# A change to a kernel

A Trainium2 kernel in raw Bass. Each change is traced through the code before it is run; then its result is given, and at the end why.

## The inputs

From the reference program:

~~~python
D_MODEL = 1024
BATCH = 1
SEQ = 256
DEPTH = 2
N_MIXERS = 2
N_A = (DEPTH + 1) // 2
N_B = DEPTH // 2
D_FF = 2816
LRU_WIDTH = D_MODEL
LRU_HEADS = 16
LRU_HEAD_DIM = LRU_WIDTH // LRU_HEADS
LRU_C = 8.0
CONV_WIDTH = 4
SG_WIDTH = D_MODEL
SG_HEADS = 8
SG_HEAD_DIM = SG_WIDTH // SG_HEADS
CHUNK = 128
NORM_EPS = 1e-6
N_META = 16
ATT_HEAD_DIM = 64
ATT_HEADS = D_MODEL // ATT_HEAD_DIM
ATT_KV_HEADS = ATT_HEADS // 8
ATT_WIDTH = ATT_HEADS * ATT_HEAD_DIM
ATT_KV_WIDTH = ATT_KV_HEADS * ATT_HEAD_DIM
WINDOW = 128
ATT_BLOCK = 128
ROT_DIM = ATT_HEAD_DIM // 4
ROPE_THETA = 500000.0
M_HEADS = 4
M_V_DIM = D_MODEL // M_HEADS
M_QK_DIM = M_V_DIM // 2
M_WIDTH = M_HEADS * M_V_DIM
M_QK_WIDTH = M_HEADS * M_QK_DIM
CHUNK_2 = 64
CONV_K = 4
MIX_WIDTH = ATT_WIDTH + M_WIDTH
SPLIT_SIZES = (ATT_WIDTH, ATT_KV_WIDTH, ATT_KV_WIDTH, ATT_WIDTH,
               M_QK_WIDTH, M_QK_WIDTH, M_WIDTH, M_HEADS, M_HEADS, M_WIDTH, M_WIDTH)
IN_WIDTH = sum(SPLIT_SIZES)
EPS = 1e-6
def setup_inputs(seed=0):
    out = dict(first_inputs(seed))
    for name, value in second_inputs(seed + 1).items():
        if name != "x":
            out[name + "_2"] = value
    return out
def setup_inputs(seed=0):
    import zlib
    import numpy as np
    out = dict(_drawn_inputs(seed))
    spreads = {}
    factors = {'rec_gate_a_b': 8.0,
     'rec_gate_x_b': 8.0,
     'sg_v_norm': 3.509,
     'norm_g_2': 8.0,
     'attn_q_norm_g_2': 8.0,
     'attn_k_norm_g_2': 8.0,
     'attn_sink_2': 8.0,
     'mlstm_conv_b_2': 46.096,
     'mlstm_b_i_2': 64.0,
     'mlstm_out_norm_g_2': 8.0}
    for name, (base, spread) in spreads.items():
        noise = np.random.default_rng([zlib.crc32(name.encode()), seed]).standard_normal(out[name].shape)
        drawn = base * np.exp(spread * noise) if base else spread * noise
        out[name] = __import__('jax').numpy.asarray(drawn.astype(out[name].dtype))
    for name, factor in factors.items():
        out[name] = (out[name] * factor).astype(out[name].dtype)
    return out
~~~

## The kernel

This version passes the check below. Parts that the changes do not touch are left out, as marked.

~~~python
import numpy as np
import concourse.bass as bass
from concourse import mybir
from contextlib import ExitStack
P = 128
D = 1024
NC8 = D // P
SEQ = 256
META = 16
L = META + SEQ
FF = 2816
NF = FF // P
DEPTH = 2
KU = 4
CU = 256
RING = 4
LEAD = 3
EPS = 1e-6
NEG = -1e30
BIG = 1e30
ATT_H, DH, M_H, QK_D = 16, 64, 4, 128
# ... lines 22 to 24 left out
AW = 3 * P
LT = [(0, 128), (128, 256), (256, 272)]
NT = len(LT)
TAIL = 16
FULL = 80
VZ = 5 * DH
NR = 2 * (NC8 + 1)
# ... lines 32 to 38 stand in the diff
    CONST_AT[_n] = _at
    _at += _w
CONST_ALL = _at
def constants():
    c = {n: np.zeros((P, w), np.float32) for n, w in CONST_W.items()}
# ... lines 44 to 48 left out
    c["amask"][:, :P] = NEG * hidden(i[:, None], i[None])
    c["amask"][:, P:] = NEG * hidden(P + i[:, None], np.arange(2 * P)[None])
    c["tmask"][:] = NEG * hidden(2 * P + i[:, None] % TAIL, np.arange(L)[None])
    c["mmask"][:] = BIG * (i[None] < i[:, None])
    half = ROT // 2
    for h0 in (0, DH):
# ... lines 55 to 62 stand in the diff
    for h0 in (0, DH):
# ... lines 64 to 72 stand in the diff
    [("ffn1_norm", 16), ("ffn2_norm", 16), ("mix_norm", 16), ("final_norm", 8), ("rec_conv_w", 32), ("rec_conv_b", 8),
     ("rec_gate_a_b", 8), ("rec_gate_x_b", 8), ("rec_lambda", 8), ("sg_v_norm", 8)],
    [("norm_g_2", 16), ("mlstm_conv_w_2", 64), ("mlstm_conv_b_2", 16), ("mlstm_out_norm_g_2", 16),
# ... lines 76 to 84 left out
        ub, pb = len(units), len(pairs)
# ... lines 86 to 114 left out
UNITS, PAIRS, PHASES = plan()
STREAM = ("kv", "mif", "aq", "mqk", "mv", "mo", "ag", "mg")
STREAM_UNITS = sum(2 * PHASES[n + "0"][2] for n in STREAM)
# ... lines 118 to 128 stand in the diff
for _v, _u in enumerate(sorted([*range(18, 35), *DOUBLE])):
    VISITS[_u].append(("att", _v))
assert _v == len(ITEMS) + 2
VISITS[24].append(("silu", 6))
VISITS[25].append(("silu", 7))
for _c in range(8):
# ... lines 135 to 142 left out
def build_stack(nc: bass.Bass, consts, x, ffn1_norm, ffn1_w_in, ffn1_w_out, mix_norm, ffn2_norm, ffn2_w_in, ffn2_w_out,
# ... lines 144 to 149 left out
    MUL, ADD, SUB, MAX, MIN = ALU.mult, ALU.add, ALU.subtract, ALU.max, ALU.min
# ... lines 151 to 154 left out
    with ExitStack() as ctx:
        def sb(name, shape, dt=fp32):
            return ctx.enter_context(nc.sbuf_tensor(name, shape, dt))
        def sem(name):
            return ctx.enter_context(nc.semaphore(name))
# ... lines 160 to 164 left out
        x_hi = sb("x_hi", [P, NC8 * L], fp32r)
        x_lo = sb("x_lo", [P, NC8 * L], fp32r)
        y_hi = sb("y_hi", [P, NF * SEQ], fp32r)
        y_lo = sb("y_lo", [P, NF * SEQ], fp32r)
        con = sb("con", [P, CONST_ALL])
        ones = sb("ones", [P, P])
# ... lines 171 to 177 stand in the diff
        eps_sq = sb("eps_sq", [P, 1])
        final_g = sb("final_g", [P, NC8])
        root_of_eps = sb("root_of_eps", [P, 1])
        work = sb("work", [P, WORK_SLOTS * L])
        pre = sb("pre", [P, 2, L + 3])
        bank = [ctx.enter_context(nc.psum_tensor(f"bank{i}", [P, 512], fp32)) for i in range(8)]
        def cst(name, rows=P):
            return con[0:rows, CONST_AT[name]:CONST_AT[name] + CONST_W[name]]
        ident, tri = cst("ident"), cst("tri")
# ... lines 187 to 189 left out
        at = [0]
        def region(slots, width=L):
            o = at[0]
            at[0] += slots * width
            assert at[0] <= WORK_SLOTS * L, at[0]
            return work[:, o:o + slots * width].rearrange("p (c n) -> p c n", n=width)
# ... lines 196 to 203 left out
        at[0] = mixer_at
# ... lines 205 to 207 left out
        at[0] = 0
# ... lines 209 to 211 left out
        k_att, k_swap, v_att = region(1)[:, 0], region(1)[:, 0], region(1)[:, 0]
# ... lines 213 to 215 left out
        score = region(2, MW)
        norm_at = at[0]
        norms = region(4, NT * NR)
        pt = region(2, AW)
        own_at = at[0]
        va_z = region(3, VZ)
# ... lines 222 to 227 stand in the diff
        att_s = region(12, 4)
        g_row = region(6)
        g_tok = region(3, 8)
        den_s = region(8, 4)
        s_b = work[:, own_at:own_at + L]
        diag = work[:, own_at + L:own_at + L + 3 * P].rearrange("p (c n) -> p c n", n=P)
        k_up = cos_g
# ... lines 235 to 247 left out
        neg_tail = sb("neg_tail", [P, 2 * DEPTH])
# ... lines 249 to 253 left out
        w_loaded = [sem(f"w_loaded{i}") for i in range(RING)]
        hi_made = sem("hi_made")
        lo_made = sem("lo_made")
        unit_done = sem("unit_done")
        first_done = sem("first_done")
        tile_read = sem("tile_read")
        act_hi = sem("act_hi")
        act_ready = sem("act_ready")
        act_new = sem("act_new")
        silu_done, gate_scaled = sem("silu_done"), sem("gate_scaled")
        meta_loaded, meta_t, meta_read, padded = (sem(n) for n in ("meta_loaded", "meta_t", "meta_read", "padded"))
        par_loaded, con_loaded, x_loaded, blk_loaded, sg_loaded, first_par = (
            sem(n) for n in ("par_loaded", "con_loaded", "x_loaded", "blk_loaded", "sg_loaded", "first_par"))
        ones_set, zero_set, cleared = sem("ones_set"), sem("zero_set"), sem("cleared")
        par_t, par_ready, xt_done, xt_read = sem("par_t"), sem("par_ready"), sem("xt_done"), sem("xt_read")
        sq_done, last_sq, sum_done, rms_done = sem("sq_done"), sem("last_sq"), sem("sum_done"), sem("rms_done")
        pool_ch, dch, ach = sem("pool_ch"), sem("dch"), sem("ach")
        meta_x, meta_hi, fin_sq, fin_sum, final_r, h_final = (
            sem(n) for n in ("meta_x", "meta_hi", "fin_sq", "fin_sum", "final_r", "h_final"))
        decay_e, decay_v = sem("decay_e"), sem("decay_v")
        conv_new, gates_mm, gates_sig, gated_in, ax_new, a2_new, mult2, mult_new = (
            sem(n) for n in ("conv_new", "gates_mm", "gates_sig", "gated_in", "ax_new", "a2_new", "mult2", "mult_new"))
        rec_gelu, rec_bx, scanned = sem("rec_gelu"), sem("rec_bx"), sem("scanned")
# ... lines 277 to 284 stand in the diff
        s_mm, s_max, s_exp, s_rec, s_prob0, s_prob = (
            sem(n) for n in ("s_mm", "s_max", "s_exp", "s_rec", "s_prob0", "s_prob"))
        s_tr, s_pt, s_pv, s_out = sem("s_tr"), sem("s_pt"), sem("s_pv"), sem("s_out")
        g_nx, g_e, g_cm, g_exp = sem("g_nx"), sem("g_e"), sem("g_cm"), sem("g_exp")
        tap0, conv2_new, qk_tanh, qk_new, mt_tr, mt_read = (
            sem(n) for n in ("tap0", "conv2_new", "qk_tanh", "qk_new", "mt_tr", "mt_read"))
        m_bc, m_qk, m_arg_new, m_exp_new, m_pt_new = (
            sem(n) for n in ("m_bc", "m_qk", "m_arg_new", "m_exp_new", "m_pt_new"))
        m_num, m_sq, m_den, m_ms, ms_read = sem("m_num"), sem("m_sq"), sem("m_den"), sem("m_ms"), sem("ms_read")
        m_diag, m_bb, m_sb, m_hm = sem("m_diag"), sem("m_bb"), sem("m_sb"), sem("m_hm")
        gate_act, ot_tr, stored = sem("gate_act"), sem("ot_tr"), sem("stored")
        ot_read = [sem(f"ot_read{g}") for g in range(4)]
# ... lines 297 to 301 left out
        for name, k in [("x_in01", 8), ("y_out01", NF), ("x_rec_b", 8), ("y_rec_out", 8), ("x_in02", 8), ("y_out02", NF),
                        ("x_in11", 8), ("y_out11", NF), ("x_sg_b", 8), ("y_sg_out", 8), ("x_in12", 8), ("y_out12", NF),
                        ("x_kv0", 8), ("y_proj0", 16), ("x_kv1", 8), ("y_proj1", 16)]:
            SPLITS[name] = cnt
# ... lines 306 to 311 stand in the diff
            sp.dma_start(con[:, 0:P], consts[:, 0:P]).then_inc(con_loaded, 16)
            t, r, k = PAR["ffn1_norm"]
            sp.dma_start(par_rows[r:r + k, t, :], ffn1_norm.rearrange("l (c p) -> (l c) p", p=P)).then_inc(first_par, 16)
# ... lines 315 to 345 left out
            for l in range(DEPTH):
                heads = attn_sink_2[l].rearrange("(g c e) -> g e c", g=2, e=2)
                for g in range(2):
                    for e in range(2):
                        src = heads[g, e].rearrange("(c o) -> c o", o=1).broadcast_to((4, TAIL))
                        dst = sink_tail[e * DH:(e + 1) * DH, 2 * l + g:2 * l + g + 1]
# ... lines 352 to 373 left out
            def gate_up(name):
# ... lines 375 to 378 left out
                def turn(i):
                    for j in range(4):
                        U = ub + j
                        wait = U - RING + 1 + 4 * i
                        load(U, cols[j % 2, j // 2, i], None if isinstance(i, int) and wait <= 0 else wait)
# ... lines 384 to 416 left out
        _c = [0] * RING
# ... lines 418 to 422 left out
        def _(pe):
            mm = nc.tensor.matmul
# ... lines 425 to 578 left out
            tr = nc.tensor.transpose
            def rows_of(g, pb):
                c0, n, ts = OUT_GROUPS[g]
                pe.wait_ge(tile_read, 2 * pb + c0 + n)
# ... lines 583 to 591 left out
            for l in range(DEPTH):
                I0 = len(ITEMS) * l
                def turn(c):
                    n = 9 * l + c
                    if c == 0:
# ... lines 597 to 632 stand in the diff
                    for t, (a, b) in enumerate(LT):
                        for w, r in enumerate((3, 5)):
                            at = 3 * P + 8 * t + 4 * w
                            i_ = tr(bank[5][0:b - a, at:at + 4], g_row[0:4, r, a:b], ident[0:4, 0:4])
                    i_.then_inc(kx_mm, 1)
                def att(v):
# ... lines 639 to 697 left out
                def ml(hd, stage):
# ... lines 699 to 713 left out
                    if stage == 1:
# ... lines 715 to 720 left out
                        for w in range(2):
                            for t, (a, b) in enumerate(LT):
                                at = (2 * hd + w) * P
                                mm(bank[6 + w][:, a:L], mvt[:, t, at:at + P], m_pt[:, MOFF[t]:MOFF[t] + L - a],
                                   start=t == 0, stop=t == 2)
                        for j, (ja, jb) in enumerate(LT):
                            for t, (a, b) in enumerate(LT[:j + 1]):
                                at = MOFF[t] + ja - a
# ... lines 729 to 741 left out
                    if stage == 3:
                        pe.wait_ge(m_diag, n + 1)
                        if hd < M_H - 1:
                            pe.wait_ge(m_pt_new, n + 2)
                        for j, (a, b) in enumerate(LT):
# ... lines 747 to 753 stand in the diff
                    if l == 0 and u[0] == 1:
                        pe.wait_ge(fin_sum, 1)
                        mm(bank[5][:, 0:L], ones[:, :], fin_sum_t, start=True, stop=False)
                        mm(bank[5][:, 0:L], epsc[:, 0:1].broadcast_to((P, P)), sumsq[:, 0:L], start=False,
                           stop=True).then_inc(sum_done, 1)
                        mm(bank[4][:, META:L], ones[:, :], sumsq[:, META:L], start=True, stop=True).then_inc(sum_done, 1)
# ... lines 760 to 776 left out
                             after=visits, tiles=1 if ph == "mif" else 2, wide_x=narrow, mid=mid)
# ... lines 778 to 788 left out
        def _(act):
# ... lines 790 to 816 left out
            def gate_turn(pb, ub, i, first=None):
# ... lines 818 to 827 left out
                for m in range(2):
                    act.wait_ge(tile_read, 2 * pb + 2 + m + 1 + o4)
                    if isinstance(i, int):
                        dst = xview(y_hi, 2 * i + m, SEQ)
                    else:
                        dst = y_hi[:, bass.ds(i * (2 * SEQ) + m * SEQ, SEQ)]
# ... lines 834 to 871 left out
            def gates(cs):
                for c in cs:
                    act.wait_ge(gates_mm, c + 1)
                    for k, (dst, b) in enumerate(((rec_a, "rec_gate_a_b"), (rec_g, "rec_gate_x_b"))):
                        activation(dst[:, c, :], bank[4 + c % 4][:, k * SEQ:(k + 1) * SEQ], ACT.Sigmoid,
                                   bias=pcol(b, c)).then_inc(gates_sig, 1)
# ... lines 878 to 939 left out
            for p in range(4):
                ahead(pb + p)
                if p == 0:
                    act.wait_ge(sg_sum, 1)
                    activation(sg_r[:, 0, :], bank[4][:, 0:2], ACT.Sqrt, scale=1.0 / D, bias=epsc[:, 0:1]).then_inc(sg_rms, 1)
# ... lines 945 to 948 left out
                for m in range(2):
                    c = 2 * p + m
                    act.wait_ge(tile_read, 2 * pb + c + 1)
# ... lines 952 to 957 left out
            def final_split(c):
                if c == 0:
                    act.wait_ge(meta_x, 1)
                    nc.scalar.copy(x_hi[:, :].rearrange("p (k n) -> p k n", n=L)[:, :, 0:META],
                                   meta_t_x.rearrange("p (k n) -> p k n", n=META)).then_inc(meta_hi, 1)
                activation(x_hi[:, c * L + META:(c + 1) * L], h[:, c, META:L], ACT.Copy,
                           scale=final_g[:, c:c + 1]).then_inc(act_hi, 1)
                activation(mv[:, c, META:L], h[:, c, META:L], ACT.Square, scale=pcol("final_norm", c)).then_inc(fin_sq, 1)
            out_phase("out12", None, split=final_split)
# ... lines 967 to 972 stand in the diff
                    act.wait_ge(tile_read, 2 * PHASES[f"kv{l}"][1] + 1 if c == 0 else 2 * PHASES[f"aq{l}"][1] + c)
                    if n >= 2:
                        act.wait_ge(turn_mm, n - 1)
# ... lines 976 to 989 stand in the diff
                        n = I0 + v - 2
                        act.wait_ge(s_tr, n + 1)
                        if v >= 4:
                            act.wait_ge(s_pv, n - 1)
                        dst = pt[:, v % 2, :]
# ... lines 995 to 1000 left out
                    if v < len(ITEMS):
# ... lines 1002 to 1004 left out
                        act.wait_ge(s_max, n + 1)
                        if v >= 2:
                            act.wait_ge(s_tr, n - 1)
                        s, pr = score[:, i, :], prob[:, i, :]
                        nm, den, es = att_s[:, 3 * i + 1, :], att_s[:, 3 * i + 2, :], att_s[:, 6 + i, :]
                        sink = sink_tail[:, 2 * l + g:2 * l + g + 1] if hd is None else sinks[:, l * ATT_H + hd:l * ATT_H + hd + 1]
# ... lines 1011 to 1017 stand in the diff
                                            accum_out=den[:, 1:2])
                        i_.then_inc(s_exp, 1)
                def silu(c):
# ... lines 1021 to 1023 left out
                    activation(gate_t[:, c % 2, :], qk[:, c, :], ACT.Tanh, scale=0.5).then_inc(qk_tanh, 1)
                def mvt_chunk(c):
                    act.wait_ge(mt_tr, NC8 * l + c + 1)
                    nc.scalar.copy(mvt[:, 0:2, c * P:(c + 1) * P], bank[6][:, 0:2 * P].rearrange("p (t n) -> p t n", n=P))
                    nc.scalar.copy(mvt[0:TAIL, 2, c * P:(c + 1) * P], bank[6][0:TAIL, 2 * P:3 * P]).then_inc(mt_read, 1)
                def ml(hd, stage):
                    n = M_H * l + hd
                    if stage == 0:
# ... lines 1032 to 1034 left out
                        def e(t, x0, x1, src):
                            a, b = LT[t]
                            return activation(m_arg[0:b - a, MOFF[t] + x0 - a:MOFF[t] + x1 - a], src, ACT.Exp, scale=-1.0,
                                              bias=g_tok[0:b - a, t, hd:hd + 1])
# ... lines 1039 to 1049 left out
                    if stage == 3:
                        act.wait_ge(m_bb, n + 1)
                        if n:
                            act.wait_ge(m_hm, n)
# ... lines 1054 to 1060 stand in the diff
                        c = 2 * p + m
                        k = c if ph == "ag" else NC8 + c
                        act.wait_ge(act_new, 16 + 16 * l + k + 1)
                        src = q if ph == "ag" else mv
                        i_ = nc.scalar.copy(y_hi[:, k * L + T0:(k + 1) * L], src[:, c, T0:L])
# ... lines 1066 to 1068 left out
                for ph in STREAM:
                    pb = PHASES[f"{ph}{l}"][1]
                    for p in range(PHASES[f"{ph}{l}"][2]):
                        for j, (U, _, _) in enumerate(units_of(pb + p)):
                            split_w(U + LEAD)
                            steps = VISITS[u]
                            if len(steps) == 1 and steps[0][0] == "ml" and steps[0][1][1] == 0:
                                ml(*steps[0][1])
                                steps = []
# ... lines 1078 to 1083 stand in the diff
                                activation(rms[:, 0:L], bank[5][:, 0:L], ACT.Sqrt, scale=1.0 / D,
                                           bias=eps_sq[:, 0:1]).then_inc(rms_done, 1)
                                act.wait_ge(sum_done, 8)
                                activation(sq[:, META:L], bank[4][:, META:L], ACT.Sqrt, scale=1.0 / D,
# ... lines 1088 to 1095 stand in the diff
                                if ph == "mqk" and p == 0:
                                    act.wait_ge(g_cm, l + 1)
                                    activation(g_row[0:4, 5, :], g_row[0:4, 5, :], ACT.Exp, scale=-1.0).then_inc(g_exp, 1)
                                if ph == "mqk":
                                    for m in range(2):
                                        c = 2 * p + m
                                        act.wait_ge(tile_read, T + m + 1)
                                        activation(qk[:, c, :], pre[:, m, 0:L], ACT.Identity,
                                                   scale=pcol("mlstm_conv_w_2", l * 4 * NC8 + c),
                                                   bias=pcol("mlstm_conv_b_2", l * NC8 + c)).then_inc(tap0, 1)
                                if ph == "mo":
                                    for m in range(2):
                                        act.wait_ge(tile_read, T + m + 1)
                                        activation(mv[:, 2 * p + m, T0:L], mv[:, 2 * p + m, T0:L], ACT.Tanh,
                                                   scale=0.5).then_inc(gate_act, 1)
                                if ph in ("ag", "mg"):
                                    for m in range(2):
                                        act.wait_ge(tile_read, T + m + 1)
                                        activation(gate_t[:, m, T0:L], gate_x[:, m, T0:L], ACT.Tanh,
# ... lines 1115 to 1121 stand in the diff
                          before=lambda: gate_chunks(*later), sq=l == 0)
            for g in range(2):
                act.wait_ge(ot_tr, g + 1)
                nc.scalar.copy(orow[:, g, 0:4 * P], bank[4 + g][:, :]).then_inc(ot_read[g], 1)
        @block.gpsimd
        def _(pool):
            nc.gpsimd.memset(ones[:, :], 1.0)
            nc.gpsimd.memset(eps_sq[:, :], EPS * EPS)
            nc.gpsimd.memset(epsc[:, :], EPS).then_inc(ones_set, 1)
            TT = nc.gpsimd.tensor_tensor
            chain = [0]
            def link(i_):
                chain[0] += 1
                i_.then_inc(pool_ch, 1)
                pool.wait_ge(pool_ch, chain[0])
# ... lines 1137 to 1169 left out
            def gate_scale(f):
                def turn(i):
                    for m in range(2):
                        pool.wait_ge(silu_done, 22 * f + m + 1 + 2 * i)
                        TT(ffn_r[:, m, :], ffn_s[:, m, :], rstd[:, META:L], MUL).then_inc(gate_scaled, 1)
# ... lines 1175 to 1201 left out
            pool.wait_ge(tile_read, 2 * PHASES["in12"][1])
# ... lines 1203 to 1206 left out
            nc.gpsimd.memset(q_tail[:, :, :], 0.0)
            nc.gpsimd.memset(k_swap, 0.0)
            nc.gpsimd.memset(r_t, 0.0)
# ... lines 1210 to 1215 stand in the diff
            nc.gpsimd.tensor_scalar(neg_tail[:, :], sink_tail[:, :], -1.0, None, MUL).then_inc(cleared, 1)
            gate_scale(3)
            h_squares(6, "out12", META)
            for l in range(DEPTH):
                I0 = len(ITEMS) * l
                def att(v):
                    if 1 <= v <= len(ITEMS):
# ... lines 1223 to 1226 left out
                        TS = nc.gpsimd.tensor_scalar
                        pool.wait_ge(s_rec, n + 1)
                        if hd is None:
                            TS(pr[:, P:L], pr[:, P:L], rec[:, 0:1], None, MUL).then_inc(s_prob, 1)
                        else:
                            TS(pr[:, P:AW], pr[:, P:AW], rec[:, 1:2], None, MUL).then_inc(s_prob, 1)
                def turn(c):
                    n = 9 * l + c
                    src = k_att if c == 0 else q[:, c - 1, :]
                    pool.wait_ge(tile_read, 2 * PHASES[f"kv{l}"][1] + 1 if c == 0 else 2 * PHASES[f"aq{l}"][1] + c)
                    if c == 0:
                        pool.wait_ge(cos_ready, l + 1)
                        if l:
                            pool.wait_ge(m_hm, M_H * l)
                    if n >= 2:
                        pool.wait_ge(q_ready, n - 1)
                    TT(qs[:, n % 2, :], src, cst("sin"), MUL)
                    TT(qc[:, n % 2, :], src, cos_g[:, 0 if c else 1, :], MUL).then_inc(qc_new, 1)
                    if c == NC8:
                        nc.gpsimd.memset(va_z[:, :, :], 0.0)
                        pool.wait_ge(qc_new, n + 1)
                        nc.gpsimd.memset(k_up[:, :, :], 0.0).then_inc(padded, 1)
# ... lines 1249 to 1264 left out
        def _(dve):
            V = nc.vector
            TT, TS, STT = V.tensor_tensor, V.tensor_scalar, V.scalar_tensor_tensor
            chain = [0]
            def link(i_):
                chain[0] += 1
                i_.then_inc(dch, 1)
                dve.wait_ge(dch, chain[0])
# ... lines 1273 to 1289 left out
            def inverse(n, T0):
                dve.wait_ge(rms_done, n + 1)
                link(V.reciprocal(rstd[:, T0:L], rms[:, T0:L]))
            def wait_tile(pr, m, off=0):
                if m == 0 and len(units_of(pr)) and pr not in ONE_TILE:
                    dve.wait_ge(first_done, FIRSTS[pr] + 1 + (off // 2 if isinstance(off, int) else 2 * off_i[0]))
# ... lines 1296 to 1307 stand in the diff
                wait_tile(pr, m, off)
                TT(dst, tile(pr, m, N), rstd[:, T0:L], MUL).then_inc(tile_read, 1)
            def gate_turn(pb, ub, i, f, count, first=None):
# ... lines 1311 to 1320 left out
                for m in range(2):
                    wait_tile(pb + 1, m, o)
                    dve.wait_ge(gate_scaled, 22 * f + m + 1 + 2 * i)
                    TT(ffn_h[:, m, :], tile(pb + 1, m, SEQ), ffn_r[:, m, :], MUL).then_inc(tile_read, 1)
# ... lines 1325 to 1547 left out
            for l in range(DEPTH):
                I0 = len(ITEMS) * l
                narrow = l == DEPTH - 1
                T0 = META if narrow else 0
# ... lines 1552 to 1560 left out
                def gates_in(pr):
                    wait_tile(pr, 1)
                    b0 = bank[(2 * pr) % 4]
                    if l:
                        dve.wait_ge(m_hm, M_H * l)
# ... lines 1566 to 1569 left out
                    V.tensor_copy(g_row[0:1, 4, 0:1], g_row[0:1, 0, 0:1]).then_inc(tile_read, 2)
                    STT(out=g_row[0:4, 1, :], in0=g_row[0:4, 0, :], scalar=-1.0, in1=g_row[0:4, 0, :], op0=MUL,
                        op1=MIN).then_inc(g_nx, 1)
                def forget_rows(part):
# ... lines 1574 to 1579 left out
                    link(V.memset(g_row[0:4, 0, :], 1.0))
                    link(V.tensor_tensor_scan(g_row[0:4, 2, :], g_row[0:4, 0, :], g_row[0:4, 1, :], 0.0, MUL, ADD))
                    link(TT(g_row[0:4, 3, :], g_row[0:4, 3, :], g_row[0:4, 2, :], SUB))
                    link(V.tensor_tensor_scan(g_row[0:4, 4, :], g_row[0:4, 3, :], g_row[0:4, 3, :], 0.0, MAX, MAX))
                    link(TT(g_row[0:4, 5, :], g_row[0:4, 2, :], g_row[0:4, 4, :], ADD))
                    TS(g_row[0:4, 5, :], g_row[0:4, 5, :], M_MIN, None, MAX).then_inc(g_cm, 1)
# ... lines 1586 to 1610 stand in the diff
                    V.tensor_copy(k_up[0:DH, 0, :], k_att[0:DH, :])
# ... lines 1612 to 1617 stand in the diff
                    V.tensor_copy(g_tok[0:TAIL, 2, :], bank[5][0:TAIL, 3 * P + 16:3 * P + 24]).then_inc(kx_read, 1)
                def att(v):
                    if v < len(ITEMS):
# ... lines 1621 to 1623 left out
                        s, mx, nm = score[:, i, :], att_s[:, 3 * i, :], att_s[:, 3 * i + 1, :]
                        dve.wait_ge(s_mm, n + 1)
                        if v >= 2:
# ... lines 1627 to 1633 stand in the diff
                            link(V.tensor_tensor_reduce(s[:, P:AW], bank[4][:, P:AW], am[:, P:AW], 1.0, NEG, ADD, MAX,
                                                        mx[:, 1:2]))
                            for t in range(2):
                                at = NR * t + 2 + hd
                                i_ = TS(nm[:, t:t + 1], mx[:, t:t + 1], norms[:, 2, at:at + 1],
                                        neg_sinks[:, l * ATT_H + hd:l * ATT_H + hd + 1], MUL, MIN)
                            i_.then_inc(s_max, 1)
                    if v >= 3:
                        g, hd = ITEMS[v - 3]
                        n = I0 + v - 3
                        if hd is None:
                            dve.wait_ge(s_pv, n + 1)
                            V.tensor_copy(q[:, 4 * g:4 * g + 4, 2 * P:L],
                                          bank[7][:, 0:DH].rearrange("p (c t) -> p c t", t=TAIL)).then_inc(s_out, 1)
                        elif hd % 2:
                            dve.wait_ge(s_pv, n + 1)
                            V.tensor_copy(q[:, hd // 2, 0:2 * P], bank[7][:, 0:2 * P]).then_inc(s_out, 1)
                def att_later(v):
                    if v < len(ITEMS):
# ... lines 1653 to 1655 left out
                        V.reciprocal(att_s[:, 8 + i, 0:2], att_s[:, 10 + i, 0:2]).then_inc(s_rec, 1)
# ... lines 1657 to 1734 left out
                def gated(ph, p):
# ... lines 1736 to 1741 left out
                    for m in range(2):
# ... lines 1743 to 1748 left out
                        else:
                            if m == 0:
                                dve.wait_ge(m_hm, M_H * l + p + 1)
                            i_ = TT(mv[:, c, T0:L], mv[:, c, T0:L], gate_x[:, m, T0:L], MUL)
                        i_.then_inc(act_new, 1)
                def gated_lo(ph, p):
                    for m in range(2):
                        c = 2 * p + m
                        k = c if ph == "ag" else NC8 + c
                        dve.wait_ge(act_hi, SPLITS[f"y_proj{l}"] + k + 1)
                        cols = slice(k * L + T0, (k + 1) * L)
                        src = q if ph == "ag" else mv
# ... lines 1761 to 1781 stand in the diff
                            scaled(pr, m, pre[:, m, 3:3 + L], L, 0)
                    if ph == "mv":
                        for m in range(2):
                            scaled(pr, m, mv[:, 2 * p + m, :], L, 0)
# ... lines 1786 to 1808 left out
                for ph in STREAM:
                    pb = PHASES[f"{ph}{l}"][1]
                    for p in range(PHASES[f"{ph}{l}"][2]):
                        pr = pb + p
                        for j, (U, _, _) in enumerate(units_of(pr)):
# ... lines 1814 to 1817 left out
                            if l == 0 and u == FINAL_AT:
                                dve.wait_ge(rms_done, 8)
                                V.reciprocal(sq[:, META:L], sq[:, META:L]).then_inc(final_r, 1)
# ... lines 1821 to 1833 left out
                                gated_lo(*gate_later)
                                gate_later = None
                            if u == 1 and l == 0:
# ... lines 1837 to 1842 stand in the diff
                                    conv(p)
                                if ph in ("ag", "mg"):
                                    gate_later = (ph, p)
                            for kind, n in steps:
                                for k_, n_ in later:
# ... lines 1848 to 1871 left out
def kernel(**inputs):
# ... lines 1873 to 1880 left out
    args = [nc.dram_tensor(n, a.shape, _mybir.dt.from_np(a.dtype), kind="ExternalInput").ap() for n, a in arrays.items()]
    for i, (shape, dtype) in enumerate(_OUTS):
        args.append(nc.dram_tensor(f"out_{i}_dram", shape, _mybir.dt.from_np(_np.dtype(dtype)), kind="ExternalOutput").ap())
# ... lines 1884 to 1886 left out
~~~

## The check

Each version is built for the chip and then run in the instruction-level simulator with its race detector on. The run must end, and the outputs must be finite and agree with the reference within bounds. A version can fail by a data race, a semaphore race, a deadlock, NaN or inf, wrong values, a read of memory that it has not written, or a refusal by the build. The simulator fills memory that was never written with NaN and refuses most reads of bytes that still belong to an earlier tile. The race detector takes semaphore waits and drains, with what follows from them, as order. Queue order serves between TensorE's matmuls and transposes, except in the row-tile case below; on another engine it does not order a compute instruction's write after an earlier compute instruction's read, whatever the distance. It also counts as data races, when nothing orders them, two engines on one PSUM bank and 32-partition quadrant, reads included; two matmuls from different row tiles of one tiling mode into one bank and quadrant; and two Pool instructions in which different Q7 cores both read or both write the same 16 partitions, the cores being counted from each operand's start partition. A wait on an engine's compute instruction covers its earlier compute instructions. Most reads of SBUF or PSUM bytes last written under another tensor's name are refused, padding included.

## Change 1, to the kernel above

~~~diff
--- before.py
+++ after.py
@@ -32,7 +32,7 @@
 MOFF = [0, L, L + (L - 128)]
 MW = MOFF[2] + 16
 C_AQ, C_KV, C_AG, C_MQK, C_MV, C_MIF, C_MO, C_MG = 0, 1024, 1280, 2304, 3328, 4352, 4360, 5384
-CONST_W = dict(ident=P, tri=P, amask=AW, tmask=L, mmask=P, rot=P, swap=P, head_mean=2, cos=L, sin=L, sel=(NC8 + 1) * P)
+CONST_W = dict(ident=P, tri=P, amask=AW, tmask=L, mmask=P, rot=P, head_mean=2, cos=L, sin=L, k_rows=P, tail_rows=P, tail_head=ATT_H)
 CONST_AT = {}
 _at = 0
 for _n, _w in CONST_W.items():
@@ -55,8 +55,12 @@
         for d in range(half):
             c["rot"][h0 + half + d, h0 + d] = -1
             c["rot"][h0 + d, h0 + half + d] = 1
-    c["swap"][i, (i + DH) % P] = 1
     c["head_mean"][i, i // DH] = 1.0 / DH
+    c["k_rows"][i // DH, i] = 1
+    c["tail_rows"][i % TAIL, i] = 1
+    for hd in range(ATT_H):
+        r = hd % 2 * DH + hd % 8 // 2 * TAIL
+        c["tail_head"][r:r + TAIL, hd] = 1
     inv = (500000.0 ** (-np.arange(0, ROT, 2, dtype=np.float32) / ROT)).astype(np.float32)
     ang = np.arange(L, dtype=np.float32)[None] * inv[:, None]
     c["cos"][:] = 1
@@ -64,9 +68,6 @@
         for k in (0, half):
             c["cos"][h0 + k:h0 + k + half] = np.cos(ang)
             c["sin"][h0 + k:h0 + k + half] = np.sin(ang)
-    for k in range(NC8 + 1):
-        for e in range(2):
-            c["sel"][2 * k + e, k * P + e * DH:k * P + (e + 1) * DH] = 1
     return np.concatenate([c[n] for n in CONST_W], 1)
 PAR = {}
 for _t, _rows in enumerate([
@@ -118,11 +119,12 @@
 ITEMS = [(g, hd) for g in range(2) for hd in [None, *range(8 * g, 8 * g + 8)]]
 VISITS = {u: [] for u in range(STREAM_UNITS)}
 for _c in range(9):
-    VISITS[5 if _c == 0 else 7 + 2 * ((_c - 1) // 2)].append(("turn", _c))
-VISITS[14].append(("rs", 0))
-VISITS[15].append(("rt", 0))
-VISITS[16].append(("rt", 1))
-VISITS[17].append(("kx", 0))
+    VISITS[5 if _c == 0 else 6 + 2 * ((_c - 1) // 2)].append(("turn", _c))
+    VISITS[6 if _c == 0 else 7 + 2 * ((_c - 1) // 2)].append(("turned", _c))
+RS_AT = 13
+VISITS[14].append(("rt", 0))
+VISITS[15].append(("rt", 1))
+VISITS[16].append(("kx", 0))
 for _c in range(6):
     VISITS[14 + 2 * (_c // 2)].append(("silu", _c))
 DOUBLE = (22, 26, 30, 32)
@@ -171,7 +173,8 @@
         par_rows = sb("par_rows", [P, 2, P])
         par = sb("par", [P, 2, P])
         rstd = sb("rstd", [P, L])
-        rms = sb("rms", [P, L])
+        rms_wide = sb("rms", [P, 2 * P + FULL])
+        rms = rms_wide[:, 0:L]
         sumsq = sb("sumsq", [P, L])
         sq = sb("sq", [P, L])
         epsc = sb("epsc", [P, 1])
@@ -222,6 +225,9 @@
         q_tail = region(2, P)
         cos_g = region(2)
         rot_g = region(2, P)
+        tail_r = region(1, 4)[:, 0]
+        tail_t = region(1, ATT_H)[:, 0]
+        eps_t = region(1, 4)[:, 0]
         qsq = score[:, :, 0:L]
         qc, qs = pt[:, :, 0:L], prob[:, :, 0:L]
         r_t = region(1)[:, 0]
@@ -277,8 +283,8 @@
         sg_gelu, sg_sqs, sg_sum, sg_rms = sem("sg_gelu"), sem("sg_sqs"), sem("sg_sum"), sem("sg_rms")
         ws_tr, ws_read, vt_tr, vt_read, sg_mm, sg_read = (
             sem(n) for n in ("ws_tr", "ws_read", "vt_tr", "vt_read", "sg_mm", "sg_read"))
-        cos_ready, qsq_new, qc_new, turn_mm, q_ready = (
-            sem(n) for n in ("cos_ready", "qsq_new", "qc_new", "turn_mm", "q_ready"))
+        cos_ready, qsq_new, qc_new, turn_mm, rot_mm, q_ready = (
+            sem(n) for n in ("cos_ready", "qsq_new", "qc_new", "turn_mm", "rot_mm", "q_ready"))
         rs_new, rt_mm, rt_read, k_ready, tail_new = (
             sem(n) for n in ("rs_new", "rt_mm", "rt_read", "k_ready", "tail_new"))
         kx_mm, kx_read, k_swapped = sem("kx_mm"), sem("kx_read"), sem("k_swapped")
@@ -306,6 +312,12 @@
             cnt += k
         def units_of(pair):
             return PAIRS[pair]
+        ONE_TILE = {PHASES[f"mif{l}"][1] for l in range(DEPTH)}
+        FIRSTS = {}
+        k_ = 0
+        for pr_ in range(len(PAIRS)):
+            FIRSTS[pr_] = k_
+            k_ += pr_ not in ONE_TILE
         SG_LOADS = 16 * (3 + 16 * DEPTH + 3)
         @block.sync
         def _(sp):
@@ -597,36 +609,36 @@
                         pe.wait_ge(rms_done, 8 + l)
                         if l:
                             pe.wait_ge(m_hm, M_H * l)
+                        for t, (a, b) in enumerate(LT):
+                            w = max(b - a, FULL)
+                            mm(bank[4][0:w, 3 * NR + t:3 * NR + t + 1], rms_wide[:, a:a + w], ident[:, 0:1], start=True, stop=True)
                     pe.wait_ge(qsq_new, n + 1)
                     for t, (a, b) in enumerate(LT):
                         at = NR * t + 2 * c
                         w = max(b - a, FULL)
-                        mm(bank[4][0:w, at:at + 2], score[:, n % 2, a:a + w], cst("head_mean"), start=True, stop=True)
+                        i_ = mm(bank[4][0:w, at:at + 2], score[:, n % 2, a:a + w], cst("head_mean"), start=True, stop=True)
+                    i_.then_inc(turn_mm, 1)
+                def turned(c):
+                    n = 9 * l + c
                     pe.wait_ge(qc_new, n + 1)
                     pe.wait_ge(cos_ready, l + 1)
                     if c >= 2:
                         pe.wait_ge(q_ready, n - 1)
                     mm(bank[5 + n % 2][:, 0:L], rot_g[:, 0 if c else 1, :], qs[:, n % 2, :], start=True,
-                       stop=True).then_inc(turn_mm, 1)
+                       stop=True).then_inc(rot_mm, 1)
                 def rt(step):
                     if step:
                         pe.wait_ge(rt_read, l + 1)
-                        at = CONST_AT["sel"]
-                        mm(bank[6][:, 0:L], con[:, at:at + P], r_t, start=True, stop=True)
-                        for c in range(NC8):
-                            at = CONST_AT["sel"] + (c + 1) * P
-                            i_ = mm(bank[7][:, c * TAIL:(c + 1) * TAIL], con[:, at:at + P], r_t[:, 2 * P:L],
-                                    start=True, stop=True)
-                        i_.then_inc(rt_mm, 1)
+                        mm(bank[7][:, 0:L], cst("k_rows"), r_t, start=True, stop=True)
+                        mm(bank[7][:, L:L + NR], cst("tail_rows"), norms[:, 3, 2 * NR:3 * NR], start=True,
+                           stop=True).then_inc(rt_mm, 1)
                         return
                     pe.wait_ge(rs_new, l + 1)
-                    pe.wait_ge(q_ready, 9 * (l + 1))
                     for t, (a, b) in enumerate(LT):
-                        i_ = tr(bank[5][0:NR, a:b], norms[0:b - a, 3, NR * t:NR * (t + 1)], ident[0:b - a, 0:b - a])
+                        i_ = tr(bank[4][0:NR, P + a:P + b], norms[0:b - a, 3, NR * t:NR * (t + 1)], ident[0:b - a, 0:b - a])
                     i_.then_inc(rt_mm, 1)
                 def kx():
-                    pe.wait_ge(k_ready, l + 1)
-                    mm(bank[4][:, 0:L], cst("swap"), k_att, start=True, stop=True)
+                    pe.wait_ge(q_ready, 9 * (l + 1))
                     for t, (a, b) in enumerate(LT):
                         tr(bank[5][0:b - a, t * P:(t + 1) * P], v_att[:, a:b], ident)
                     pe.wait_ge(g_exp, l + 1)
@@ -747,7 +759,7 @@
                             sum_of = ones[:, :] if j < 2 else tri[:, TAIL - 1:TAIL].broadcast_to((P, P))
                             i_ = mm(bank[5][:, a:b], sum_of, diag[:, j, 0:b - a], start=True, stop=True)
                         i_.then_inc(m_bb, 1)
-                do = dict(turn=turn, rs=lambda n: None, rt=rt, kx=lambda n: kx(), att=att,
+                do = dict(turn=turn, turned=turned, rt=rt, kx=lambda n: kx(), att=att,
                           silu=lambda n: None, mvt=mvt_chunk, ml=lambda hs: ml(*hs))
                 u = [0]
                 def visits(j):
@@ -967,6 +979,13 @@
             for l in range(DEPTH):
                 I0 = len(ITEMS) * l
                 T0 = META if l == DEPTH - 1 else 0
+                def raw_tile(pr, m, dst, N):
+                    act.wait_ge(tile_read, 2 * pr + m)
+                    if m == 0:
+                        act.wait_ge(first_done, FIRSTS[pr] + 1)
+                    else:
+                        act.wait_ge(unit_done, units_of(pr)[-1][0] + 1)
+                    nc.scalar.copy(dst, bank[(2 * pr + m) % 4][:, 0:N]).then_inc(tile_read, 1)
                 def turn(c):
                     n = 9 * l + c
                     src = k_att if c == 0 else q[:, c - 1, :]
@@ -976,14 +995,23 @@
                     if c == 0 and l:
                         act.wait_ge(m_hm, M_H * l)
                     activation(qsq[:, n % 2, :], src, ACT.Square).then_inc(qsq_new, 1)
-                def rt():
-                    act.wait_ge(rt_mm, 2 * l + 1)
-                    nc.scalar.copy(r_t[0:NR, :], bank[5][0:NR, 0:L]).then_inc(rt_read, 1)
+                def rt(step):
+                    if step == 0:
+                        act.wait_ge(rt_mm, 2 * l + 1)
+                        nc.scalar.copy(r_t[0:NR, :], bank[4][0:NR, P:P + L]).then_inc(rt_read, 1)
+                        return
+                    act.wait_ge(q_ready, 9 * (l + 1))
+                    for g in range(2):
+                        for e in range(2):
+                            i_ = nc.scalar.copy(
+                                q_tail[g * DH:(g + 1) * DH, g, e * DH:(e + 1) * DH].rearrange("p (c t) -> p c t", t=TAIL),
+                                q[e * DH:(e + 1) * DH, 4 * g:4 * g + 4, 2 * P:L])
+                        i_.then_inc(tail_new, 1)
                 def kx():
-                    act.wait_ge(kx_mm, l + 1)
+                    act.wait_ge(k_ready, l + 1)
                     act.wait_ge(padded, l + 2)
-                    nc.scalar.copy(k_swap[DH:P, :], bank[4][DH:P, 0:L])
-                    nc.scalar.copy(k_up[0:DH, 1, :], bank[4][0:DH, 0:L]).then_inc(k_swapped, 1)
+                    nc.scalar.copy(k_swap[DH:P, :], k_att[0:DH, :])
+                    nc.scalar.copy(k_up[0:DH, 1, :], k_att[DH:P, :]).then_inc(k_swapped, 1)
                 def att(v):
                     if 2 <= v <= len(ITEMS) + 1:
                         g, hd = ITEMS[v - 2]
@@ -1011,7 +1039,8 @@
                         activation(es[:, 0:2], nm[:, 0:2], ACT.Exp, bias=sink)
                         rq = [norms[:, 3, NR * t + 2 + hd:NR * t + 3 + hd] for t in range(2)] if hd is not None else None
                         if hd is None:
-                            i_ = activation(pr[:, 0:L], s[:, 0:L], ACT.Exp, bias=nm[:, 0:1], accum_out=den[:, 0:1])
+                            i_ = activation(pr[:, 0:L], s[:, 0:L], ACT.Exp, scale=tail_r[:, g:g + 1], bias=nm[:, 0:1],
+                                            accum_out=den[:, 0:1])
                         else:
                             activation(pr[:, 0:P], s[:, 0:P], ACT.Exp, scale=rq[0], bias=nm[:, 0:1], accum_out=den[:, 0:1])
                             i_ = activation(pr[:, P:AW], s[:, P:AW], ACT.Exp, scale=rq[1], bias=nm[:, 1:2],
@@ -1054,7 +1083,7 @@
                         nc.scalar.copy(s_b, bank[5][:, 0:L]).then_inc(m_sb, 1)
                 def nothing(n):
                     return None
-                do = dict(turn=turn, rs=nothing, rt=lambda n: rt() if n == 0 else None, kx=lambda n: kx(), att=att,
+                do = dict(turn=turn, turned=nothing, rt=rt, kx=lambda n: kx(), att=att,
                           silu=silu, mvt=mvt_chunk, ml=lambda hs: ml(*hs))
                 def gate_chunks(ph, p):
                     for m in range(2):
@@ -1078,6 +1107,10 @@
                             if later:
                                 gate_chunks(*later)
                                 later = None
+                            if u == 1:
+                                if l:
+                                    act.wait_ge(m_hm, M_H * l)
+                                raw_tile(pb, 0, k_att, L)
                             if u == 1 and l == 0:
                                 root_table()
                                 act.wait_ge(sum_done, 7)
@@ -1088,8 +1121,13 @@
                                            bias=epsc[:, 0:1]).then_inc(rms_done, 1)
                             if u == 0 and l == 1:
                                 root(8, 0)
+                            if u == 3:
+                                turn(0)
                             if j == 1:
                                 T = 2 * (pb + p)
+                                if ph == "aq":
+                                    for m in range(2):
+                                        raw_tile(pb + p, m, q[:, 2 * p + m, T0:L], L - T0)
                                 if ph == "mif":
                                     act.wait_ge(g_nx, l + 1)
                                     activation(g_row[0:4, 2, :], g_row[0:4, 1, :], ACT.Exp).then_inc(g_e, 1)
@@ -1115,7 +1153,7 @@
                                                    scale=0.5).then_inc(gate_act, 1)
                                     later = (ph, p)
                             for kind, n in [s for s in steps if s[0] != "turn"] + \
-                                    [s for s in VISITS[min(u + 1, STREAM_UNITS - 1)] if s[0] == "turn"]:
+                                    [s for s in VISITS[min(u + 1, STREAM_UNITS - 1)] if s[0] == "turn" and s[1]]:
                                 do[kind](n)
                             u += 1
                 out_phase(f"proj{l}", (lambda c: pcol("norm_g_2", NC8 + c)) if l == 0 else None, N=L, T0=0,
@@ -1210,6 +1248,7 @@
             nc.gpsimd.memset(g_row[:, 4, :], 0.0)
             nc.gpsimd.memset(pt[:, :, :], 0.0)
             nc.gpsimd.memset(m_pt[:, MOFF[2]:MW], 0.0)
+            nc.gpsimd.memset(rms_wide[:, L:2 * P + FULL], 1.0)
             nc.gpsimd.memset(mvt[:, 2, :], 0.0).then_inc(padded, 1)
             pool.wait_ge(sg_loaded, SG_LOADS)
             nc.gpsimd.tensor_scalar(neg_sinks[:, :], sinks[:, :], -1.0, None, MUL)
@@ -1296,12 +1335,6 @@
                 else:
                     dve.wait_ge(unit_done, units_of(pr)[-1][0] + 1 + off)
             off_i = [0]
-            ONE_TILE = {PHASES[f"mif{l}"][1] for l in range(DEPTH)}
-            FIRSTS = {}
-            k_ = 0
-            for pr_ in range(len(PAIRS)):
-                FIRSTS[pr_] = k_
-                k_ += pr_ not in ONE_TILE
             def tile(pr, m, N):
                 return bank[(2 * pr + m) % 4][:, 0:N]
             def scaled(pr, m, dst, N, T0, off=0):
@@ -1586,25 +1619,29 @@
                 def rs():
                     dve.wait_ge(turn_mm, 9 * (l + 1))
                     W = 2 * NR
-                    TS(norms[:, 0, 0:W], bank[4][:, 0:W], EPS, None, ADD)
-                    link(TS(norms[0:TAIL, 0, W:W + NR], bank[4][0:TAIL, W:W + NR], EPS, None, ADD))
+                    token_eps()
+                    for t in range(2):
+                        TS(norms[:, 0, NR * t:NR * (t + 1)], bank[4][:, NR * t:NR * (t + 1)], eps_t[:, t:t + 1], None, ADD)
+                    link(TS(norms[0:TAIL, 0, W:W + NR], bank[4][0:TAIL, W:W + NR], eps_t[0:TAIL, 2:3], None, ADD))
                     rsqrt(norms[:, 3, :], norms[:, 0, :], norms[:, 1, :])
                     TS(norms[:, 2, :], norms[:, 3, :], -1.0, None, MUL).then_inc(rs_new, 1)
+                def token_eps():
+                    at = 3 * NR
+                    TS(eps_t[:, 0:2], bank[4][:, at:at + 2], EPS, None, MUL)
+                    link(TS(eps_t[0:TAIL, 2:3], bank[4][0:TAIL, at + 2:at + 3], EPS, None, MUL))
+                    TT(eps_t[:, 0:2], eps_t[:, 0:2], bank[4][:, at:at + 2], MUL)
+                    link(TT(eps_t[0:TAIL, 2:3], eps_t[0:TAIL, 2:3], bank[4][0:TAIL, at + 2:at + 3], MUL))
                 def turn(c):
                     n = 9 * l + c
                     dst = k_att if c == 0 else q[:, c - 1, :]
-                    dve.wait_ge(turn_mm, n + 1)
+                    dve.wait_ge(rot_mm, n + 1)
                     TT(dst, bank[5 + n % 2][:, 0:L], qc[:, n % 2, :], ADD).then_inc(q_ready, 1)
                 def rt():
                     dve.wait_ge(rt_mm, 2 * l + 2)
-                    TT(k_att, k_att, bank[6][:, 0:L], MUL).then_inc(k_ready, 1)
-                    for g in range(2):
-                        for e in range(2):
-                            i_ = TT(q_tail[g * DH:(g + 1) * DH, g, e * DH:(e + 1) * DH].rearrange("p (c t) -> p c t", t=TAIL),
-                                    q[e * DH:(e + 1) * DH, 4 * g:4 * g + 4, 2 * P:L],
-                                    bank[7][e * DH:(e + 1) * DH, 4 * g * TAIL:4 * (g + 1) * TAIL].rearrange(
-                                        "p (c t) -> p c t", t=TAIL), MUL)
-                        i_.then_inc(tail_new, 1)
+                    TT(k_att, k_att, bank[7][:, 0:L], MUL).then_inc(k_ready, 1)
+                    link(TT(tail_t, bank[7][:, L + 2:L + NR], cst("tail_head"), MUL))
+                    link(V.tensor_reduce(tail_r[:, 0:2], tail_t.rearrange("p (g n) -> p g n", g=2), mybir.AxisListType.X, ADD))
+                    TS(tail_r[:, 2:4], tail_r[:, 0:2], -1.0, None, MUL)
                 def kx():
                     dve.wait_ge(kx_mm, l + 1)
                     dve.wait_ge(padded, l + 2)
@@ -1612,6 +1649,7 @@
                     for t, (a, b) in enumerate(LT):
                         i_ = V.tensor_copy(va_z[0:b - a, t, DH:VZ].rearrange("p (g n) -> p g n", n=P)[:, :, 0:DH],
                                            bank[5][0:b - a, t * P:(t + 1) * P].rearrange("p (g n) -> p g n", n=DH))
+                    dve.wait_ge(k_swapped, l + 1)
                     link(i_)
                     V.memset(k_att[0:DH, :], 0.0)
                     V.tensor_copy(g_tok[:, 0:2, :], bank[5][:, 3 * P:3 * P + 16].rearrange("p (t n) -> p t n", n=8))
@@ -1627,7 +1665,7 @@
                             dve.wait_ge(s_exp, n - 1)
                         if hd is None:
                             link(V.tensor_tensor_reduce(s[:, 0:L], bank[4][:, 0:L], cst("tmask"), 1.0, NEG, ADD, MAX, mx[:, 0:1]))
-                            TS(nm[:, 0:1], mx[:, 0:1], -1.0, neg_tail[:, 2 * l + g:2 * l + g + 1], MUL, MIN).then_inc(s_max, 1)
+                            TS(nm[:, 0:1], mx[:, 0:1], tail_r[:, 2 + g:3 + g], neg_tail[:, 2 * l + g:2 * l + g + 1], MUL, MIN).then_inc(s_max, 1)
                         else:
                             am = cst("amask")
                             V.tensor_tensor_reduce(s[:, 0:P], bank[4][:, 0:P], am[:, 0:P], 1.0, NEG, ADD, MAX, mx[:, 0:1])
@@ -1761,21 +1799,20 @@
                         TT(y_lo[:, cols], src[:, c, T0:L], y_hi[:, cols].bitcast(fp32), SUB).then_inc(act_ready, 1)
                 def nothing(n):
                     return None
-                do = dict(turn=turn, rs=lambda n: rs(), rt=lambda n: rt() if n else None, kx=lambda n: kx(), att=att,
+                do = dict(turn=nothing, turned=turn, rt=lambda n: rt() if n else None, kx=lambda n: kx(), att=att,
                           silu=nothing, mvt=nothing, ml=lambda hs: ml(*hs))
                 do_later = dict(att=att_later, ml=lambda hs: ml_later(*hs))
                 def tiles(ph, p, pr):
                     if ph == "kv":
-                        scaled(pr, 0, k_att, L, 0)
+                        dve.wait_ge(tile_read, 2 * pr + 1)
                         scaled(pr, 1, v_att, L, 0)
                         tables()
                     if ph == "mif":
                         gates_in(pr)
                     if ph == "aq":
-                        for m in range(2):
-                            scaled(pr, m, q[:, 2 * p + m, T0:L], L - T0, T0)
                         forget_rows(p)
                     if ph == "mqk":
+                        dve.wait_ge(tile_read, 2 * pr)
                         for m in range(2):
                             if p:
                                 dve.wait_ge(conv2_new, NC8 * l + 2 * p)
@@ -1837,6 +1874,8 @@
                                 inverse(6, 0)
                             if u == 0 and l == 1:
                                 inverse(8, 0)
+                            if u == RS_AT:
+                                rs()
                             if j == 1:
                                 tiles(ph, p, pr)
                                 if ph == "mqk":
~~~

### Trace

1. Hunks in order.
 - Constants: `swap` and `sel` go; `k_rows` (128 columns), `tail_rows` (128) and `tail_head` (16) come.
 - Visits: `rs` leaves the table for `RS_AT = 13`. `turn` goes to 5, 6, 8, 10, 12 and a new `turned` to 6, 7, 9, 11, 13. `rt` goes to 14 and 15, `kx` to 16.
 - Buffers: `rms` becomes a slice of a 336-column tensor; `tail_r`, `tail_t`, `eps_t` (24 columns) enter `work`.
 - Semaphore `rot_mm`; `ONE_TILE` and `FIRSTS` move outward.
 - TensorE: rms columns in bank 4, split turn, `rt` in banks 4 and 7, `kx` without the swap.
 - ScalarE: `raw_tile`, tail copies, k copies, a scale on the tail exp.
 - Pool: memset of the rms pad.
 - VectorE: `token_eps`, `rt`, a `k_swapped` wait, tile waits.

2. Arithmetic. Formerly q was raw times `rstd`, then scaled by 1/sqrt(mean(q²)+EPS). Now q is raw, and the factor is 1/sqrt(mean(raw²)+EPS·rms²), which is the same product. `rms_wide[:, a:a+w]` against `ident[:, 0:1]` picks partition 0, whose rms is replicated, and `token_eps` forms EPS·rms·rms. For v, `scaled` keeps `rstd`. The values agree.

3. Tail scale. `tail_rows` puts token i%16 on partition i. `tail_head` marks r = hd%2·64 + hd%8//2·16, and hd 13 gives 64+32=96, matching e=1, c=2 in `sink_tail`. The reduce over 8 heads of a group leaves one factor per partition. The max is multiplied by `tail_r[:, 2 + g]` (negative) and the exp by `tail_r[:, g]`. The mask becomes -1e30·r, still far below any score.

4. Tile counter with two incrementing engines: can a wait be met by the wrong one? For kv, ScalarE waits `tile_read` 2pr, then increments. VectorE runs `dve.wait_ge(tile_read, 2 * pr + 1)` before tile 1. mif follows on VectorE with +2. For aq, ScalarE waits 2pr+m each time, and VectorE at mqk runs `dve.wait_ge(tile_read, 2 * pr)`. Every handover has a wait, so each value has one producer.

5. Does early `raw_tile` at u=1 close a cycle? For l=0 it waits `first_done`, then ScalarE makes the rms that `inverse(6, 0)` awaits on VectorE. Units 0 and 1 had `split_w(U + LEAD)` three units ahead. TensorE's printed sums at u=1 need `fin_sum`, which follows squares issued before the stream. No printed line makes kv's first tile depend on that rms. In layer 1, rms is made at u=0, before this wait.

6. Turn pipeline. ScalarE `turn(0)` at u=3 gives `qsq_new` 1; TensorE `turn(0)` runs at 5. At u=5 ScalarE copies aq 0, then turns 1 and 2; turn 2 waits `turn_mm` 1, given at TensorE visit 5. Visit 6 is turned 0, turn 1, turn 2. Visit 7 runs turned 1 and 2, the latter needing `q_ready` 1 from turned 0. Last trip: turns 7 and 8 at ScalarE u=11 need `turn_mm` 6 and 7, both made at visit 10; TensorE runs them at 12, turned at 13. `rs` on VectorE at u=13 needs `turn_mm` 9 from visit 12. No cycle.

7. VectorE overwrites q after `rot_mm` only. Is the Square read covered? TensorE waited `qsq_new` in `turn(c)` before issuing `turned(c)`, and `qc_new` in `turned(c)`. `rot_mm` therefore carries both reads.

8. Pad of rms: 336-272=64 columns, memset to 1.0 by Pool under the same tensor. Nothing in `turn` waits `padded`. Pool issues `h_squares(6, ...)` after the memset, and the sum matmul behind `rms_done` consumes those squares, so `pe.wait_ge(rms_done, 8 + l)` carries the order, provided the left-out square handshake is as its names say.

9. Bank 4: head means fill columns 0–53 and rms 54–56; every matmul is a start, so nothing accumulates. The Trainium skill's PSUM page says a start clears bits, not data, so earlier columns survive. VectorE reads at 13, and TensorE transposes into 128–399 only after `rs_new`. ScalarE's read ends at `rt_read`, which `rt(1)` waits for before scores reuse the bank. Bank 5 for v transposes is released by `pe.wait_ge(q_ready, 9 * (l + 1))`.

10. Bank 7: columns 0–271 and 272–289 fit 512. `tail_new` no longer follows VectorE's read. The next printed-chain writer is a PV product, which comes after s_max, s_exp and the probabilities; VectorE's linked tail read precedes that s_max. Each VectorE instruction takes one PSUM tensor, as the skill's PSUM page demands.

11. k path. ScalarE waits `k_ready` and copies `k_att` halves into `k_swap` and `k_up`. VectorE clears `k_att[0:DH]` only after `dve.wait_ge(k_swapped, l + 1)`, and ScalarE's wait needs nothing from that later clear. `tail_new` still rises twice per layer.

12. Unlinked `TS(tail_r[:, 2:4], ...)`: does the first tail item read it too early? A `link` around the score reduction stands between, and its wait covers the earlier instruction; ScalarE follows `s_max`.

13. New full-height read: `norms[:, 3, 2 * NR:3 * NR]` takes 128 partitions, while only 16 hold tokens in group 2. Rows 16 up meet zeros in `tail_rows`, harmless if finite. `rsqrt` already covered all rows, so they are written; their seed and any overlay at `norm_at` are left out. An infinity or NaN there would poison every tail factor. No printed line shows one.

14. ScalarE writes `k_att` before `sum_done`, earlier than VectorE did. An overlay with `fin_sum_t` would matter, but its place is left out. The 24 extra `work` columns meet an assertion whose bound is also left out; `con` shrinks by 1280-272=1008 columns.

15. Weighing: no printed line gives a fault. The riskiest new access is the ScalarE write of `k_att` and q beside VectorE's tiles, closed by `act.wait_ge(tile_read, 2 * pr + m)` with the `m_hm` wait. Unseen risks are the unused rows of `norms` and overlays in `work`. The forecast is a pass with moderate confidence.

Verdict before the run: it passes the check (chance of passing: 64 in 100).

### Result

The version passed the check. It also gave the right result on a Trainium2 chip.

## Why change 1 passed

A near version failed with a data race:

~~~text
PsumBankConflict: PSUM bank conflict (core 0): DVE READ(bank4) and the earlier PE WRITE(bank4) both use PSUM bank 4, partitions 0-31, and nothing orders them: the earlier instruction is PE instruction #7740 and engine DVE is only synchronized with PE instructions through #7709.
Prior Instruction I-5754 :  PE Matmult out=[dt.float32@bank4_set+40:[[512, 80], [1, 2]]] in=[dt.float32@con_set+1168:[[1986, 128], [1, 2]], dt.float32@work_set+11440:[[17680, 128], [1, 80]]] start_tensor_calc=True stop_tensor_calc=True tile_size=(128, 128) tile_position=(0, 0)  update:S[turn_mm]++1
[cut]
~~~

From that version to this one:

~~~diff
--- before.py
+++ after.py
@@ -1620,4 +1620,5 @@
                     dve.wait_ge(turn_mm, 9 * (l + 1))
                     W = 2 * NR
+                    token_eps()
                     for t in range(2):
                         TS(norms[:, 0, NR * t:NR * (t + 1)], bank[4][:, NR * t:NR * (t + 1)], eps_t[:, t:t + 1], None, ADD)
@@ -1634,7 +1635,4 @@
                     n = 9 * l + c
                     dst = k_att if c == 0 else q[:, c - 1, :]
-                    if c == 0:
-                        dve.wait_ge(turn_mm, n + 1)
-                        token_eps()
                     dve.wait_ge(rot_mm, n + 1)
                     TT(dst, bank[5 + n % 2][:, 0:L], qc[:, n % 2, :], ADD).then_inc(q_ready, 1)
~~~

The place most easily broken is bank 4. TensorE writes all head means into columns 0–53 of it and the rms columns 54–56 in `turn(0)`; VectorE must read both. In this version `token_eps()` sits in `rs()`, behind `dve.wait_ge(turn_mm, 9 * (l + 1))`, so all nine turns of the layer have finished. TensorE's next printed write there, the `rt` transposes, waits `rs_new`, which follows the reads.

The near version called `token_eps()` from VectorE's `turn(0)` after `dve.wait_ge(turn_mm, n + 1)`, which is met by TensorE's turn 0 alone. Visit 6 on TensorE runs turned 0, then turns 1 and 2, and both turns write bank 4. The message's write has 80 partitions, offset 40 and `turn_mm`: with NR=18, 18·2+2·2=40, so it is the third matmul of turn 2. The DVE read is not named in the lines shown; it is the one in `token_eps`, the only call that the diff moves, since the reads in `rs` wait for all nine turns. VectorE was synchronized only through #7709, before #7740.

Rule: two engines may not use one PSUM bank and 32-partition quadrant unordered, even at disjoint columns. The check states it for the bank and quadrant, the message reports such a pair, and the Trainium skill's PSUM page gives the collision as a chip error, disjoint columns included. The near version on a chip: not run.

The trace in hindsight. The forecast was right. Steps 6 and 9 decided it: `rs` needs `turn_mm` 9 from visit 12, and the transposes come "only after `rs_new`", and here `token_eps()` runs inside `rs`. The near version kept both waits but called `token_eps()` ahead of the first. Step 15 ranked the ScalarE write of `k_att` and q as riskiest, so the decisive spot was closed but not singled out. The recounted figures hold: 24 work columns, 1008 fewer constant columns, 64 pad columns, bank 4 columns 0–56 and 128–399, bank 7 up to column 289. Steps 5, 8, 10, 13 and 14 leaned on left-out lines; the pass settles for the simulator the finite rows of `norms`, the overlays in `work` and the space bound, and the chip run gave the right result.

To carry over. When a change adds another engine's read of a PSUM bank that TensorE fills over several turns, check that the read's wait counts the last of those turns that do not themselves wait for the read, not just the one that wrote the columns read, and that the next write to the bank waits for the read.
